# A change to a kernel

A Trainium2 kernel in Tile. Each change is traced through the code before it is run; then its result is given, and at the end why.

## The inputs

From the reference program:

~~~python
D_MODEL = 2048
BATCH = 1
SEQ = 256
DEPTH = 1
MIX_WIDTH = D_MODEL
ATTN_WIDTH = MIX_WIDTH // 2
CONV_WIDTH = MIX_WIDTH - ATTN_WIDTH
DIFF_HEAD_DIM = 64
DIFF_V_DIM = 2 * DIFF_HEAD_DIM
N_DIFF_HEADS = ATTN_WIDTH // DIFF_V_DIM
IN_COLS = 3 * ATTN_WIDTH + 2 * CONV_WIDTH
CONV_KERNEL = 31
D_FF = 5632
ROPE_THETA = 10000.0
Q_BLOCK = 128
RMS_EPS = 1e-6
LN_EPS = 1e-5
FFN_RESIDUAL_WEIGHT = 0.5
N_MOD = 9
POS_OFFSET_MAX = 1024
kernel_name = 'hybrid_diffattn_conformer_macaron_block'
_drawn_inputs = setup_inputs
def setup_inputs(seed: int = 0) -> dict:
    key = jax.random.key(seed)
    ks = jax.random.split(key, 32)
    f32 = jnp.float32
    D, F, L = D_MODEL, D_FF, DEPTH
    def nrm(k, shape, s):
        return jax.random.normal(k, shape, f32) * s
    gate_offset = jnp.repeat(jnp.tile(jnp.array([0.0, 0.0, 1.0], f32), 3), D)
    positions = (jnp.arange(SEQ, dtype=jnp.int32)[None, :]
                 + jax.random.randint(ks[2], (BATCH, 1), 0, POS_OFFSET_MAX, dtype=jnp.int32))
    return {
        'x': nrm(ks[0], (BATCH, SEQ, D), 1.0),
        'c': nrm(ks[1], (BATCH, D), 1.0),
        'positions': positions,
        'w_ada': nrm(ks[3], (L, D, N_MOD * D), 0.1 * D ** -0.5),
        'b_ada': nrm(ks[4], (L, N_MOD * D), 0.02) + gate_offset,
        'ffn1_norm': 1.0 + nrm(ks[5], (L, D), 0.02),
        'ffn1_w_gu': nrm(ks[6], (L, D, 2 * F), D ** -0.5),
        'ffn1_w_down': nrm(ks[7], (L, F, D), F ** -0.5),
        'mix_norm': 1.0 + nrm(ks[8], (L, D), 0.02),
        'w_in': nrm(ks[9], (L, D, IN_COLS), D ** -0.5),
        'q_norm': 1.0 + nrm(ks[10], (L, DIFF_HEAD_DIM), 0.02),
        'k_norm': 1.0 + nrm(ks[11], (L, DIFF_HEAD_DIM), 0.02),
        'lambda_q1': nrm(ks[12], (L, DIFF_HEAD_DIM), 0.1),
        'lambda_k1': nrm(ks[13], (L, DIFF_HEAD_DIM), 0.1),
        'lambda_q2': nrm(ks[14], (L, DIFF_HEAD_DIM), 0.1),
        'lambda_k2': nrm(ks[15], (L, DIFF_HEAD_DIM), 0.1),
        'subln': 1.0 + nrm(ks[16], (L, DIFF_V_DIM), 0.02),
        'conv_w': nrm(ks[17], (L, CONV_KERNEL, CONV_WIDTH), CONV_KERNEL ** -0.5),
        'conv_b': nrm(ks[18], (L, CONV_WIDTH), 0.02),
        'conv_ln_g': 1.0 + nrm(ks[19], (L, CONV_WIDTH), 0.02),
        'conv_ln_b': nrm(ks[20], (L, CONV_WIDTH), 0.02),
        'w_out': nrm(ks[21], (L, MIX_WIDTH, D), MIX_WIDTH ** -0.5),
        'ffn2_norm': 1.0 + nrm(ks[22], (L, D), 0.02),
        'ffn2_w_gu': nrm(ks[23], (L, D, 2 * F), D ** -0.5),
        'ffn2_w_down': nrm(ks[24], (L, F, D), F ** -0.5),
    }
def setup_inputs(seed=0):
    import zlib
    import numpy as np
    out = dict(_drawn_inputs(seed))
    spreads = {}
    factors = {'ffn1_norm': 5.569,
     'mix_norm': 3.45,
     'q_norm': 6.116,
     'k_norm': 6.576,
     'lambda_q2': 200.0,
     'subln': 155.055,
     'conv_b': 14.206,
     'conv_ln_g': 179.092,
     'conv_ln_b': 186.564,
     'ffn2_norm': 29.802,
     'lambda_q1': 3.284}
    for name, (base, spread) in spreads.items():
        noise = np.random.default_rng([zlib.crc32(name.encode()), seed]).standard_normal(out[name].shape)
        drawn = base * np.exp(spread * noise) if base else spread * noise
        out[name] = __import__('jax').numpy.asarray(drawn.astype(out[name].dtype))
    for name, factor in factors.items():
        out[name] = (out[name] * factor).astype(out[name].dtype)
    return out
~~~

## The kernel

This version passes the check below.

~~~python
from collections import deque
from contextlib import ExitStack, nullcontext
import numpy as np
import concourse.bass as bass
import concourse.tile as tile
from concourse import mybir
from concourse._compat import with_exitstack
F32 = mybir.dt.float32
F32R = mybir.dt.float32r
BF16 = mybir.dt.bfloat16
I32 = mybir.dt.int32
AF = mybir.ActivationFunctionType
ALU = mybir.AluOpType
AX = mybir.AxisListType
P = 128
D = 2048
S = 256
NT = 2
KT = 16
F = 5632
NCH = 22
NFT = 44
H = 8
DH = 64
CK = 31
UNITS = 3
ADA_OUT = 0.8
PRE = 3
DVE_COLS = 4
TAPS = 7
RMS_EPS = 1e-6
LN_EPS = 1e-5
LAM_INIT = 0.8 - 0.6 * float(np.exp(-0.3 * 0))
NEG = -1e30
_COLS = {}
def _cols():
    pos = 0
    for name, n in (("bada", 144), ("n1", 16), ("nm", 16), ("n2", 16), ("convw", 8 * CK), ("convb", 8),
                    ("lng", 8), ("lnb", 8), ("subln", 1), ("qn", DH), ("kn", DH), ("lam", 4 * DH),
                    ("inv", 32), ("ident", P), ("mask", P)):
        _COLS[name] = (pos, n)
        pos += n
    return pos
NCOLS = _cols()
@with_exitstack
def block_kernel(ctx: ExitStack, tc: tile.TileContext, x_in, c_in, pos_in, w_ada, small, w_gu1, w_dn1,
                 w_in, w_out, w_gu2, w_dn2, out):
    nc = tc.nc
    const = ctx.enter_context(tc.tile_pool(name="const", bufs=1))
    blkp = ctx.enter_context(tc.tile_pool(name="blkp", bufs=32))
    rawp = ctx.enter_context(tc.tile_pool(name="rawp", bufs=4))
    whp = ctx.enter_context(tc.tile_pool(name="whp", bufs=4))
    wlp = ctx.enter_context(tc.tile_pool(name="wlp", bufs=4))
    tmpp = ctx.enter_context(tc.tile_pool(name="tmpp", bufs=6))
    smp = ctx.enter_context(tc.tile_pool(name="smp", bufs=8))
    dramp = ctx.enter_context(tc.tile_pool(name="dramp", bufs=1, space=bass.MemoryType.DRAM))
    accp = ctx.enter_context(tc.tile_pool(name="accp", bufs=6, space=bass.MemoryType.PSUM))
    tpp = ctx.enter_context(tc.tile_pool(name="tpp", bufs=2, space=bass.MemoryType.PSUM))
    uid = [0]
    def nm(s):
        uid[0] += 1
        return f"{s}_{uid[0]}"
    def blk(shape, dtype=F32):
        return blkp.tile(shape, dtype, tag="blk", name=nm("blk"))
    def tmp(shape, dtype=F32):
        return tmpp.tile(shape, dtype, tag="tmp", name=nm("tmp"))
    def sm(shape, tag="sm"):
        return smp.tile(shape, F32, tag=tag, name=nm(tag))
    def acc_tile(shape=(P, 512)):
        return accp.tile(list(shape), F32, tag="acc", name=nm("acc"))
    def tp_tile(shape=(P, 512)):
        return tpp.tile(list(shape), F32, tag="tp", name=nm("tp"))
    c_bc = const.tile([P, D], F32, name="c_bc")
    c_row = [blk([1, 1024]) for _ in range(2)]
    ones_r = tmp([1, P])
    nc.gpsimd.memset(ones_r, 1.0)
    for i in range(2):
        nc.sync.dma_start(out=c_row[i], in_=c_in[:, i * 1024:(i + 1) * 1024])
        for j in range(2):
            pc = acc_tile()
            nc.tensor.matmul(pc, ones_r, c_row[i][:, j * 512:(j + 1) * 512], start=True, stop=True)
            o = (2 * i + j) * 512
            nc.scalar.activation(out=c_bc[:, o:o + 512], in_=pc, func=AF.Silu)
    cst = const.tile([P, NCOLS], F32, name="cst")
    pos_i = const.tile([P, NT], I32, name="pos_i")
    def col(name):
        p0, n = _COLS[name]
        return cst[:, p0:p0 + n]
    ident = col("ident")
    identb = const.tile([P, P], BF16, name="identb")
    maskb = const.tile([P, P], BF16, name="maskb")
    half = const.tile([P, 8], F32, name="half")
    nc.gpsimd.memset(half, -0.5)
    def rstd_of(ss, n, count, eps):
        nc.vector.tensor_scalar(out=ss, in0=ss, scalar1=1.0 / count, scalar2=eps, op0=ALU.mult, op1=ALU.add)
        nc.gpsimd.tensor_tensor(out=ss, in0=ss, in1=half[:, :n], op=ALU.pow)
    bg = deque()
    def fill(n):
        while n > 0 and bg:
            bg.popleft()()
            n -= 1
    def drain():
        while bg:
            bg.popleft()()
    ada_cols = {}
    def ada(j):
        g = j // 8
        if j % 8 == 0:
            ada_cols[g] = const.tile([P, 8], F32, name=f"ada{g}")
        raw = rawp.tile([P, D], F32, tag="raw", name=nm("raw"))
        nc.sync.dma_start(out=raw, in_=w_ada[j])
        nc.vector.tensor_tensor_reduce(out=raw, in0=raw, in1=c_bc, scale=1.0, scalar=0.0, op0=ALU.mult,
                                       op1=ALU.add, accum_out=ada_cols[g][:, j % 8:j % 8 + 1])
        if j % 2 == 1:
            p0, o = _COLS["bada"][0] + j - 1, j % 8 - 1
            nc.vector.tensor_add(out=ada_cols[g][:, o:o + 2], in0=ada_cols[g][:, o:o + 2], in1=cst[:, p0:p0 + 2])
    ada_next = [0]
    credit = [0.0]
    def ada_until(j):
        while ada_next[0] < j:
            ada(ada_next[0])
            ada_next[0] += 1
    def ada_share(r, limit):
        credit[0] += r
        while credit[0] >= 1.0:
            credit[0] -= 1.0
            if ada_next[0] < limit:
                ada(ada_next[0])
                ada_next[0] += 1
    mods = {}
    scales = const.tile([P, 3 * KT], F32, name="scales")
    def modulation(base, k, norm):
        if (base, k) not in mods:
            j = base + 2 * k
            a = ada_cols[j // 8]
            G = scales[:, base // 3 + k:base // 3 + k + 1]
            nc.vector.scalar_tensor_tensor(out=G, in0=a[:, j % 8:j % 8 + 1], scalar=1.0, in1=col(norm)[:, k:k + 1],
                                           op0=ALU.add, op1=ALU.mult)
            mods[base, k] = (G, a[:, j % 8 + 1:j % 8 + 2])
        return mods[base, k]
    def gate(base, scale):
        g = sm([P, KT], "gate")
        for i in range(2):
            nc.vector.tensor_scalar(out=g[:, 8 * i:8 * i + 8], in0=ada_cols[base // 8 + i], scalar1=scale,
                                    scalar2=None, op0=ALU.mult)
        tp = tp_tile()
        nc.tensor.transpose(tp[:KT, :P], g, ident)
        row = tmp([KT, P])
        nc.scalar.copy(out=row, in_=tp[:KT, :P])
        line = dramp.tile([KT, P], F32, name=nm("gate_line"))
        nc.sync.dma_start(out=line, in_=row)
        res = []
        for pr in range(2):
            b = blk([P, 2, 512])
            src = line[8 * pr:8 * pr + 8, :].rearrange("k p -> (k p)").partition_broadcast(P)
            nc.sync.dma_start(out=b.rearrange("p a b -> p (a b)"), in_=src)
            res += [b[:, 0, :], b[:, 1, :]]
        return res
    def w_tile(src, held=False):
        raw = rawp.tile([P, 4, 512], F32, tag="raw", name=nm("raw"))
        nc.sync.dma_start(out=raw, in_=src.rearrange("p (k n) -> p k n", k=4))
        parts = []
        for h in range(2):
            hi = blk([P, 2, 512], F32R) if held else whp.tile([P, 2, 512], F32R, tag="whi", name=nm("whi"))
            nc.scalar.copy(out=hi, in_=raw[:, 2 * h:2 * h + 2, :])
            lo = blk([P, 2, 512], F32R) if held else wlp.tile([P, 2, 512], F32R, tag="wlo", name=nm("wlo"))
            nc.vector.tensor_sub(out=lo, in0=raw[:, 2 * h:2 * h + 2, :], in1=hi.bitcast(F32))
            parts.append((hi, lo))
        return lambda j: (parts[j // 2][0][:, j % 2, :], parts[j // 2][1][:, j % 2, :])
    def mm3(acc, a, w, start, stop):
        ah, al = a
        wh, wl = w
        nc.tensor.matmul(acc, ah, wh, start=start, stop=False)
        nc.tensor.matmul(acc, ah, wl, start=False, stop=False)
        nc.tensor.matmul(acc, al, wh, start=False, stop=stop)
    def mm_tile(accs, w, act, k0, start, stop, ts=(0, 1)):
        for j in range(4):
            for t in ts:
                mm3(accs[t], act(k0 + j, t), w(j), start and j == 0, stop and j == 3)
    def split_from_psum(tp, hi, lo):
        nc.scalar.copy(out=hi, in_=tp)
        nc.vector.tensor_sub(out=lo, in0=tp, in1=hi.bitcast(F32))
    x = []
    def square_sum(n, t, dst, vec=False):
        q = tmp([P, 512])
        if vec:
            nc.vector.tensor_tensor_reduce(out=q, in0=x[n][:, t, :], in1=x[n][:, t, :], scale=1.0, scalar=0.0,
                                           op0=ALU.mult, op1=ALU.add, accum_out=dst[:, t, n:n + 1])
            return
        nc.scalar.activation(out=q, in_=x[n][:, t, :], func=AF.Square, accum_out=dst[:, t, n:n + 1])
    class Norm:
        def __init__(self, base, norm, ss_, dve_cols=2):
            self.base, self.norm, self.ss, self.dve_cols = base, norm, ss_, dve_cols
            self.r = [None] * NT
            self.hh, self.hl = [None] * 4, [None] * 4
            self.done = set()
        def rstd(self, t):
            r = sm([P, 1], "rstd")
            nc.vector.tensor_reduce(out=r, in_=self.ss[:, t, :], axis=AX.X, op=ALU.add)
            rstd_of(r, 1, D, RMS_EPS)
            self.r[t] = r
        def begin(self, kb, t, vec):
            if self.r[t] is None:
                self.rstd(t)
            if self.hh[kb] is None:
                self.hh[kb], self.hl[kb] = blk([P, 4, S], F32R), blk([P, 4, S], F32R)
            xn = tmp([P, 512])
            if vec:
                nc.vector.tensor_scalar(out=xn, in0=x[kb][:, t, :], scalar1=self.r[t], scalar2=None, op0=ALU.mult)
            else:
                nc.scalar.activation(out=xn, in_=x[kb][:, t, :], func=AF.Identity, scale=self.r[t])
            tp = tp_tile((P, 4, P))
            for j in range(4):
                nc.tensor.transpose(tp[:, j, :], xn[:, j * P:(j + 1) * P], ident)
            return tp, tmp([P, 4, P])
        def tile(self, st_, kb, t, j):
            tp, hf = st_
            G, SH = modulation(self.base, 4 * kb + j, self.norm)
            hi = self.hh[kb][:, j, t * P:(t + 1) * P]
            nc.vector.tensor_scalar(out=hf[:, j, :], in0=tp[:, j, :], scalar1=G, scalar2=SH, op0=ALU.mult,
                                    op1=ALU.add)
            nc.scalar.copy(out=hi, in_=hf[:, j, :])
            self.last = nc.vector.tensor_sub(out=self.hl[kb][:, j, t * P:(t + 1) * P], in0=hf[:, j, :],
                                             in1=hi.bitcast(F32))
        def piece(self, kb, t, fine=False):
            if (kb, t) in self.done:
                return
            self.done.add((kb, t))
            st_ = self.begin(kb, t, fine)
            if fine:
                for j in range(4):
                    self.tile(st_, kb, t, j)
                return
            tp, hf = st_
            hi = self.hh[kb][:, :, t * P:(t + 1) * P]
            lo = self.hl[kb][:, :, t * P:(t + 1) * P]
            for j in range(4):
                G, SH = modulation(self.base, 4 * kb + j, self.norm)
                if j < self.dve_cols:
                    nc.vector.tensor_scalar(out=hf[:, j, :], in0=tp[:, j, :], scalar1=G, scalar2=SH, op0=ALU.mult,
                                            op1=ALU.add)
                else:
                    nc.scalar.activation(out=hf[:, j, :], in_=tp[:, j, :], func=AF.Identity, scale=G, bias=SH)
            nc.scalar.copy(out=hi, in_=hf)
            nc.vector.tensor_sub(out=lo, in0=hf, in1=hi.bitcast(F32))
        def act(self, k, t):
            sl_ = (slice(None), k % 4, slice(t * P, (t + 1) * P))
            return self.hh[k // 4][sl_], self.hl[k // 4][sl_]
    HOLD = 3
    HOLD_DN = 2
    def ffn(st, w_gu, w_dn, gate_base, ada_a, ada_b, nxt, n_a2):
        base = st.base
        act = st.act
        parts = [None] * NCH
        last_part = [None]
        def stage_a(c, w, accs, ts):
            mm_tile(accs, w, act, 0, True, True, ts)
            if parts[c] is None:
                parts[c] = blk([P, NT, 512])
            for t in ts:
                last_part[0] = nc.scalar.copy(out=parts[c][:, t, :], in_=accs[t])
        def pieces(after=None):
            for kb in range(1, 4 if after else 3):
                if ada_next[0] >= base + 8 * kb + 8:
                    with tc.issue_after(after.ins) if after else nullcontext():
                        for t in range(NT):
                            st.piece(kb, t)
        if not st.done:
            sts = [st.begin(0, t, True) for t in range(NT)]
            accs, ws = [[acc_tile() for _ in range(NT)] for _ in range(3)], []
            for j in range(4):
                ada_until(base + 2 * j + 2)
                if j < 3:
                    ws.append(w_tile(w_gu[j, 0], True))
                for t in range(NT):
                    st.done.add((0, t))
                    st.tile(sts[t], 0, t, j)
            for j in range(4):
                for c in range(3):
                    for t in range(NT):
                        mm3(accs[c][t], act(j, t), ws[c](j), j == 0, j == 3)
            for c in range(3):
                parts[c] = blk([P, NT, 512])
                for t in range(NT):
                    nc.scalar.copy(out=parts[c][:, t, :], in_=accs[c][t])
        else:
            first = [(c, w_tile(w_gu[c, 0], c > 0), [acc_tile() for _ in range(NT)]) for c in range(3)]
            for t in range(NT):
                for c, w, accs in first:
                    stage_a(c, w, accs, (t,))
            with tc.issue_after(st.last.ins):
                ada_share(ada_a[0] * 3, ada_a[1])
        for c in range(3, NCH):
            w = w_tile(w_gu[c, 0])
            stage_a(c, w, [acc_tile() for _ in range(NT)], (0, 1))
            ada_share(ada_a[0], ada_a[1])
            pieces()
        start_of = [1] * NCH
        for c in range(3, 3 + n_a2):
            ada_until(base + 16)
            pieces(last_part[0])
            w = w_tile(w_gu[c, 1])
            accs = [acc_tile() for _ in range(NT)]
            mm_tile(accs, w, act, 4, True, True)
            for t in range(NT):
                nc.vector.tensor_add(out=parts[c][:, t, :], in0=accs[t], in1=parts[c][:, t, :])
            ada_share(ada_a[0], ada_a[1])
            start_of[c] = 2
        aT = [None] * NCH
        def finish(c, accs):
            p = parts[c]
            tp = tp_tile((P, 2, S))
            for t in range(NT):
                nc.vector.tensor_add(out=p[:, t, :], in0=accs[t], in1=p[:, t, :])
                nc.scalar.activation(out=p[:, t, :256], in_=p[:, t, :256], func=AF.Silu)
                nc.vector.tensor_mul(out=p[:, t, 256:], in0=p[:, t, :256], in1=p[:, t, 256:])
                for i in range(2):
                    nc.tensor.transpose(tp[:, i, t * P:(t + 1) * P], p[:, t, 256 + i * P:256 + (i + 1) * P], ident)
            a = blk([P, 2, 2, S], F32R)
            split_from_psum(tp, a[:, 0], a[:, 1])
            aT[c] = a
        groups = [[0, 1, 2]] + [[c] for c in range(3, NCH)]
        pend = []
        for g in groups:
            accs = {c: [acc_tile() for _ in range(NT)] for c in g}
            for pc in range(start_of[g[0]], 4):
                ada_until(base + 8 * pc + 8)
                pieces(last_part[0])
                for c in g:
                    w = w_tile(w_gu[c, pc])
                    mm_tile(accs[c], w, act, 4 * pc, pc == start_of[c], pc == 3)
                    if len(g) > 1:
                        ada_share(ada_a[0], ada_a[1])
                        pieces(last_part[0])
                    else:
                        ada_share(ada_b[0], ada_b[1])
                    if pc == start_of[c]:
                        while pend:
                            finish(*pend.pop(0))
            for c in g:
                pend.append((c, accs[c]))
        def a_act(k, t):
            a = aT[k // 2]
            return a[:, 0, k % 2, t * P:(t + 1) * P], a[:, 1, k % 2, t * P:(t + 1) * P]
        gbc = None
        def evac(n, accs, ts=(0, 1)):
            for t in ts:
                m = tmp([P, 512])
                nc.vector.tensor_mul(out=m, in0=accs[t], in1=gbc[n])
                nc.vector.tensor_add(out=x[n][:, t, :], in0=x[n][:, t, :], in1=m)
                if nxt is None:
                    nc.sync.dma_start(out=out[t * P:(t + 1) * P, n * 512:(n + 1) * 512], in_=x[n][:, t, :])
                else:
                    square_sum(n, t, nxt.ss)
        prev = None
        for n in range(4):
            accs = [acc_tile() for _ in range(NT)]
            held = []
            for pc in range(11):
                hold = n == 3 and pc >= 11 - HOLD_DN
                w = w_tile(w_dn[n, pc], hold and pc == 10)
                ada_share(ada_b[0], ada_b[1])
                if hold:
                    held.append((pc, w))
                    continue
                mm_tile(accs, w, a_act, 4 * pc, pc == 0, pc == 10)
                if pc == 0:
                    while pend:
                        finish(*pend.pop(0))
                    if prev is not None:
                        evac(*prev)
                        prev = None
                if n == 0 and pc == 6 and nxt is norm_m:
                    attention_constants()
                if n == 0 and pc == 2:
                    ada_until(gate_base + 16)
                    gbc = gate(gate_base, 0.5)
            if held:
                if nxt is not None:
                    ada_until(nxt.base + 32)
                for t in range(NT):
                    for pc, w in held:
                        mm_tile(accs, w, a_act, 4 * pc, pc == 0, pc == 10, (t,))
                    evac(n, accs, (t,))
                    if nxt is not None:
                        nxt.piece(0, t, True)
            prev = (n, accs)
    gcs = {}
    nlam = const.tile([P, 1], F32, name="nlam")
    sl = const.tile([P, 1], F32, name="sl")
    lsum = const.tile([P, 2], F32, name="lsum")
    def attention_constants():
        nc.vector.tensor_copy(out=identb, in_=ident)
        nc.vector.tensor_copy(out=maskb, in_=col("mask"))
        pos_f = const.tile([P, NT], F32, name="pos_f")
        nc.vector.tensor_copy(out=pos_f, in_=pos_i)
        ang = const.tile([P, NT, 32], F32, name="ang")
        for t in range(NT):
            nc.vector.tensor_scalar(out=ang[:, t, :], in0=col("inv"), scalar1=pos_f[:, t:t + 1], scalar2=None,
                                    op0=ALU.mult)
        trig = tmp([P, 2, NT, 32])
        two_pi = 2.0 * np.pi
        pieces, rest = [], two_pi
        for bits in (5, 13, 21):
            v = float(np.floor(rest * 2.0 ** bits) / 2.0 ** bits)
            pieces.append(v)
            rest -= v
        pieces.append(float(np.float32(rest)))
        magic = 1.5 * 2.0 ** 23
        for i, (quarter, shift) in enumerate(((0.25, np.pi / 2), (0.0, 0.0))):
            kq = tmp([P, NT, 32])
            nc.vector.tensor_scalar(out=kq, in0=ang, scalar1=1.0 / two_pi, scalar2=quarter, op0=ALU.mult, op1=ALU.add)
            nc.vector.tensor_scalar(out=kq, in0=kq, scalar1=magic, scalar2=None, op0=ALU.add)
            nc.vector.tensor_scalar(out=kq, in0=kq, scalar1=-magic, scalar2=None, op0=ALU.add)
            r = trig[:, i]
            src = ang
            for v in pieces:
                nc.vector.scalar_tensor_tensor(out=r, in0=kq, scalar=-v, in1=src, op0=ALU.mult, op1=ALU.add)
                src = r
            if shift:
                nc.vector.tensor_scalar(out=r, in0=r, scalar1=shift, scalar2=None, op0=ALU.add)
            nc.vector.tensor_scalar(out=r, in0=r, scalar1=3.1415925, scalar2=-3.1415925, op0=ALU.min, op1=ALU.max)
        nc.scalar.activation(out=trig, in_=trig, func=AF.Sin)
        for name, sc in (("qn", 0.125), ("kn", 1.0)):
            g = col(name)
            gc = const.tile([P, NT, DH], F32, name=f"gc_{name}")
            gs = const.tile([P, NT, DH], F32, name=f"gs_{name}")
            for t in range(NT):
                for h2 in range(2):
                    o = slice(32 * h2, 32 * h2 + 32)
                    r = slice(32 - 32 * h2, 64 - 32 * h2)
                    nc.vector.scalar_tensor_tensor(out=gc[:, t, o], in0=trig[:, 0, t, :], scalar=sc, in1=g[:, o],
                                                   op0=ALU.mult, op1=ALU.mult)
                    nc.vector.scalar_tensor_tensor(out=gs[:, t, o], in0=trig[:, 1, t, :], scalar=sc if h2 else -sc,
                                                   in1=g[:, r], op0=ALU.mult, op1=ALU.mult)
            gcs[name] = (gc, gs)
        lam_p = col("lam")
        for i in range(2):
            lt = tmp([P, DH])
            nc.vector.tensor_tensor_reduce(out=lt, in0=lam_p[:, 2 * i * DH:(2 * i + 1) * DH],
                                           in1=lam_p[:, (2 * i + 1) * DH:(2 * i + 2) * DH], scale=1.0, scalar=0.0,
                                           op0=ALU.mult, op1=ALU.add, accum_out=lsum[:, i:i + 1])
        nc.vector.tensor_scalar(out=sl, in0=col("subln"), scalar1=1.0 - LAM_INIT, scalar2=None, op0=ALU.mult)
    norm1 = Norm(0, "n1", sm([P, NT, 4], "ss"))
    norm_m = Norm(48, "nm", sm([P, NT, 4], "ss"), DVE_COLS)
    norm2 = Norm(96, "n2", sm([P, NT, 4], "ss"))
    for n in range(4):
        b = blk([P, NT, 512])
        nc.sync.dma_start(out=b, in_=x_in[:, n * 512:(n + 1) * 512].rearrange("(t p) n -> p t n", p=P))
        x.append(b)
        for t in range(NT):
            square_sum(n, t, norm1.ss, t == 1)
    nc.sync.dma_start(out=cst, in_=small)
    nc.sync.dma_start(out=pos_i, in_=pos_in)
    ffn(norm1, w_gu1, w_dn1, 32, (0.78, 32), (0.67, 96), norm_m, 5)
    st = norm_m
    act = st.act
    upad = [None] * 4
    ytile = [blk([P, 4, S]) for _ in range(2)]
    def conv_tap(cc, i, j):
        ct = 2 * cc + i
        y = ytile[ct // 4][:, ct % 4, :]
        p0 = _COLS["convw"][0] + ct * CK + j
        w = cst[:, p0:p0 + 1]
        u = upad[cc][:, i, j:j + S]
        if j == 0:
            b0 = _COLS["convb"][0] + ct
            nc.scalar.activation(out=y, in_=u, func=AF.Identity, scale=w, bias=cst[:, b0:b0 + 1])
        else:
            nc.vector.scalar_tensor_tensor(out=y, in0=u, scalar=w, in1=y, op0=ALU.mult, op1=ALU.add)
    def conv_chunk(cc, accs):
        tp = tp_tile((P, 2, S))
        for t in range(NT):
            sg = tmp([P, 256])
            nc.scalar.activation(out=sg, in_=accs[t][:, 256:], func=AF.Sigmoid)
            u = tmp([P, 256])
            nc.vector.tensor_mul(out=u, in0=accs[t][:, :256], in1=sg)
            for i in range(2):
                nc.tensor.transpose(tp[:, i, t * P:(t + 1) * P], u[:, i * P:(i + 1) * P], ident)
        ub = blk([P, 2, S + CK - 1])
        nc.gpsimd.memset(ub[:, :, :CK - 1], 0.0)
        nc.scalar.copy(out=ub[:, :, CK - 1:], in_=tp)
        upad[cc] = ub
        for j in range(CK):
            for i in range(2):
                bg.append(lambda i=i, j=j: conv_tap(cc, i, j))
    qT, kz, vv, rq_of = {}, {}, {}, {}
    def qk_chunk(name, g, accs):
        gc, gs = gcs["qn" if name == "q" else "kn"]
        if name == "q":
            dst = blk([P, 4, S])
            qT[g] = dst
        else:
            dst = [blk([P, 4, S]) for _ in range(2)]
            nc.gpsimd.memset(dst[0][DH:, :, :], 0.0)
            nc.gpsimd.memset(dst[1][:DH, :, :], 0.0)
            kz[g] = dst
        for t in range(NT):
            a3 = accs[t].rearrange("p (h d) -> p h d", d=DH)
            sq = tmp([P, 8, DH])
            rs = sm([P, 8], "rs8")
            for i in range(8):
                nc.scalar.activation(out=sq[:, i, :], in_=a3[:, i, :], func=AF.Square, accum_out=rs[:, i:i + 1])
            rstd_of(rs, 8, DH, RMS_EPS)
            if name == "q":
                rq_of[g, t] = rs
            A = tmp([P, 8, DH])
            nc.vector.tensor_mul(out=A, in0=a3, in1=gc[:, t, :].unsqueeze(1).to_broadcast([P, 8, DH]))
            B = tmp([P, 8, DH])
            for h2 in range(2):
                o = slice(32 * h2, 32 * h2 + 32)
                r = slice(32 - 32 * h2, 64 - 32 * h2)
                nc.vector.tensor_mul(out=B[:, :, o], in0=a3[:, :, r],
                                     in1=gs[:, t, o].unsqueeze(1).to_broadcast([P, 8, 32]))
            nc.vector.tensor_add(out=A, in0=A, in1=B)
            if name == "k":
                for i in range(8):
                    nc.scalar.activation(out=A[:, i, :], in_=A[:, i, :], func=AF.Identity, scale=rs[:, i:i + 1])
            tp = tp_tile((P, 4, P))
            Af = A.rearrange("p h d -> p (h d)")
            for i in range(4):
                nc.tensor.transpose(tp[:, i, :], Af[:, i * P:(i + 1) * P], ident)
            ts = slice(t * P, (t + 1) * P)
            if name == "q":
                nc.scalar.copy(out=dst[:, :, ts], in_=tp)
            else:
                nc.scalar.copy(out=dst[0][:DH, :, ts], in_=tp[:DH])
                nc.scalar.copy(out=dst[1][DH:, :, ts], in_=tp[DH:])
    def v_chunk(g, accs):
        v = blk([P, NT, 512])
        for t in range(NT):
            nc.scalar.copy(out=v[:, t, :], in_=accs[t])
        vv[g] = v
    mh, ml = [None] * 4, [None] * 4
    avs = {}
    aTs_of = {}
    def attn_probs(g, qb, hh_):
        nk = qb + 1
        sc = acc_tile((P, 2, S))
        for m in range(2):
            for kb in range(nk):
                o = sc[:, m, kb * P:(kb + 1) * P]
                nc.tensor.matmul(o, qT[g][:, hh_, qb * P:(qb + 1) * P], kz[g][m][:, hh_, kb * P:(kb + 1) * P],
                                 start=True, stop=kb != qb)
                if kb == qb:
                    nc.tensor.matmul(o, identb, maskb, start=False, stop=True)
        nmax = sm([P, 2], "nmax")
        nc.vector.tensor_reduce(out=nmax, in_=sc[:, :, :nk * P], axis=AX.X, op=ALU.max, negate=True)
        rq = rq_of[g, qb][:, 2 * hh_:2 * hh_ + 2]
        nc.vector.tensor_mul(out=nmax, in0=nmax, in1=rq)
        pr = tmp([P, 2, S])
        sums = sm([P, 2], "sums")
        for m in range(2):
            nc.scalar.activation(out=pr[:, m, :nk * P], in_=sc[:, m, :nk * P], func=AF.Exp, bias=nmax[:, m:m + 1],
                                 scale=rq[:, m:m + 1], accum_out=sums[:, m:m + 1])
        nc.vector.reciprocal(out=sums, in_=sums)
        nc.vector.tensor_mul(out=sums[:, 1:2], in0=sums[:, 1:2], in1=nlam)
        nc.scalar.activation(out=pr[:, 1, :nk * P], in_=pr[:, 1, :nk * P], func=AF.Identity, scale=sums[:, 1:2])
        nc.vector.scalar_tensor_tensor(out=pr[:, 0, :nk * P], in0=pr[:, 0, :nk * P], scalar=sums[:, 0:1],
                                       in1=pr[:, 1, :nk * P], op0=ALU.mult, op1=ALU.add)
        tp = tp_tile((P, 2, P))
        for kb in range(nk):
            nc.tensor.transpose(tp[:, kb, :], pr[:, 0, kb * P:(kb + 1) * P], ident)
        if hh_ == 0:
            aTs_of[g, qb] = blk([P, 4, 2, P])
        nc.scalar.copy(out=aTs_of[g, qb][:, hh_, :nk, :], in_=tp[:, :nk, :])
    def attn_av(g, qb, hh_):
        nk = qb + 1
        aTs = aTs_of[g, qb][:, hh_]
        if hh_ == 0:
            avs[(g, qb)] = acc_tile((P, 4, P))
        av = avs[(g, qb)]
        for kb in range(nk):
            nc.tensor.matmul(av[:, hh_, :], aTs[:, kb, :], vv[g][:, kb, hh_ * P:(hh_ + 1) * P],
                             start=kb == 0, stop=kb == nk - 1)
        if hh_ == 3:
            sq = tmp([P, 4, P])
            rs = sm([P, 4], "rs4")
            for i in range(4):
                nc.scalar.activation(out=sq[:, i, :], in_=av[:, i, :], func=AF.Square, accum_out=rs[:, i:i + 1])
            rstd_of(rs, 4, 2 * DH, RMS_EPS)
            on = tmp([P, 4, P])
            for i in range(4):
                nc.scalar.activation(out=on[:, i, :], in_=av[:, i, :], func=AF.Identity, scale=rs[:, i:i + 1])
            tp2 = tp_tile((P, 4, P))
            for i in range(4):
                nc.tensor.transpose(tp2[:, i, :], on[:, i, :], ident)
            if mh[g] is None:
                mh[g], ml[g] = blk([P, 4, S], F32R), blk([P, 4, S], F32R)
            ts = slice(qb * P, (qb + 1) * P)
            hi = mh[g][:, :, ts]
            nc.scalar.activation(out=hi, in_=tp2, func=AF.Identity, scale=sl)
            nc.vector.scalar_tensor_tensor(out=ml[g][:, :, ts], in0=tp2, scalar=sl, in1=hi.bitcast(F32),
                                           op0=ALU.mult, op1=ALU.subtract)
    def conv_ln():
        ones = tmp([P, 1])
        nc.gpsimd.memset(ones, 1.0 / 1024.0)
        def channel_mean(src):
            m = tp_tile((P, NT))
            for t in range(NT):
                for ct in range(8):
                    nc.tensor.matmul(m[:, t:t + 1], src[ct // 4][:, ct % 4, t * P:(t + 1) * P], ones,
                                     start=ct == 0, stop=ct == 7)
            return m
        def spread(v):
            r = tp_tile((P, S))
            for t in range(NT):
                nc.tensor.transpose(r[:, t * P:(t + 1) * P], v[:, t:t + 1].to_broadcast([P, P]), ident)
            return r
        mv = sm([P, NT], "rv")
        nc.vector.tensor_copy(out=mv, in_=channel_mean(ytile))
        mean = spread(mv)
        sqs = []
        for b in range(2):
            nc.vector.tensor_sub(out=ytile[b], in0=ytile[b], in1=mean.unsqueeze(1).to_broadcast([P, 4, S]))
            q = blk([P, 4, S])
            nc.scalar.activation(out=q, in_=ytile[b], func=AF.Square)
            sqs.append(q)
        rv = sm([P, NT], "rv")
        nc.vector.tensor_scalar(out=rv, in0=channel_mean(sqs), scalar1=LN_EPS, scalar2=None, op0=ALU.add)
        nc.gpsimd.tensor_tensor(out=rv, in0=rv, in1=half[:, :NT], op=ALU.pow)
        rs = spread(rv)
        for b in range(2):
            nc.vector.tensor_mul(out=ytile[b], in0=ytile[b], in1=rs.unsqueeze(1).to_broadcast([P, 4, S]))
            g0, b0 = _COLS["lng"][0] + 4 * b, _COLS["lnb"][0] + 4 * b
            for i in range(4):
                nc.scalar.activation(out=ytile[b][:, i, :], in_=ytile[b][:, i, :], func=AF.Silu,
                                     scale=cst[:, g0 + i:g0 + i + 1], bias=cst[:, b0 + i:b0 + i + 1])
            mh[2 + b], ml[2 + b] = blk([P, 4, S], F32R), blk([P, 4, S], F32R)
            nc.scalar.copy(out=mh[2 + b], in_=ytile[b])
            nc.vector.tensor_sub(out=ml[2 + b], in0=ytile[b], in1=mh[2 + b].bitcast(F32))
    kinds = [("q", 0), ("k", 0), ("q", 1), ("k", 1), ("v", 0), ("v", 1)]
    probs, avq = deque(), deque()
    def finish_mix(ci, accs):
        if ci < 4:
            conv_chunk(ci, accs)
            return
        kind, g = kinds[ci - 4]
        if kind == "v":
            v_chunk(g, accs)
            avq.extend((g, qb, h_) for qb in range(2) for h_ in range(4))
        else:
            qk_chunk(kind, g, accs)
            if kind == "k":
                if g == 0:
                    nc.scalar.activation(out=lsum, in_=lsum, func=AF.Exp)
                    nc.vector.tensor_sub(out=nlam, in0=lsum[:, 1:2], in1=lsum[:, 0:1])
                    nc.vector.tensor_scalar(out=nlam, in0=nlam, scalar1=-LAM_INIT, scalar2=None, op0=ALU.add)
                probs.extend((g, qb, h_) for qb in range(2) for h_ in range(4))
    pend = []
    first = [(c, w_tile(w_in[c, 0], c > 0), [acc_tile() for _ in range(NT)]) for c in range(HOLD)]
    for t in range(NT):
        for c, w, accs in first:
            mm_tile(accs, w, act, 0, True, False, (t,))
    for ci in range(10):
        p0 = 1 if ci < HOLD else 0
        accs = first[ci][2] if ci < HOLD else [acc_tile() for _ in range(NT)]
        for pc in range(p0, 4):
            for t in range(NT):
                st.piece(pc, t)
            w = w_tile(w_in[ci, pc], ci == 0 and pc <= PRE)
            mm_tile(accs, w, act, 4 * pc, pc == 0, pc == 3)
            if pc == p0:
                while pend:
                    finish_mix(*pend.pop(0))
            fill(TAPS)
            for _ in range(UNITS):
                if probs:
                    attn_probs(*probs.popleft())
                if avq:
                    attn_av(*avq.popleft())
        pend.append((ci, accs))
    while pend:
        finish_mix(*pend.pop(0))
    while probs:
        attn_probs(*probs.popleft())
    drain()
    while avq:
        attn_av(*avq.popleft())
    conv_ln()
    gbc = gate(80, 1.0)
    def m_act(k, t):
        return mh[k // 4][:, k % 4, t * P:(t + 1) * P], ml[k // 4][:, k % 4, t * P:(t + 1) * P]
    def evac_out(n, accs, ts=(0, 1)):
        for t in ts:
            m = tmp([P, 512])
            nc.vector.tensor_mul(out=m, in0=accs[t], in1=gbc[n])
            nc.vector.tensor_add(out=x[n][:, t, :], in0=x[n][:, t, :], in1=m)
            square_sum(n, t, norm2.ss)
    accs = {}
    def out_tile(n, pc, start, stop, held=False):
        w = w_tile(w_out[n, pc], held)
        if start:
            accs[n] = [acc_tile() for _ in range(NT)]
        if held:
            return w
        mm_tile(accs[n], w, m_act, 4 * pc, start, stop)
        ada_share(ADA_OUT, 112)
    for pc in range(4):
        for n in range(3):
            out_tile(n, pc, pc == 0, pc == 3)
    held = []
    out_tile(3, 0, True, False)
    for pc in range(1, 4):
        held.append((pc, out_tile(3, pc, False, False, True)))
    for n in range(3):
        evac_out(n, accs[n])
    ada_until(104)
    for t in range(NT):
        for pc, w in held:
            mm_tile(accs[3], w, m_act, 4 * pc, False, pc == 3, (t,))
        evac_out(3, accs[3], (t,))
        norm2.piece(0, t, True)
    ffn(norm2, w_gu2, w_dn2, 128, (0.78, 128), (0.5, 144), None, 3)
def _f(a):
    return np.ascontiguousarray(a)
def _layout(inputs):
    g = {k: np.asarray(v) for k, v in inputs.items()}
    def cols(v, n):
        return v.reshape(n, P).T
    order = []
    for sh, sc, gt in ((0, 1, 2), (3, 4, 5), (6, 7, 8)):
        for k in range(KT):
            order += [(sc, k), (sh, k)]
        order += [(gt, k) for k in range(KT)]
    rows = [m * KT + k for m, k in order]
    w_ada = g["w_ada"][0].T.reshape(144, P, D)[rows]
    b_ada = g["b_ada"][0].reshape(144, P)[rows].T
    def rep(v):
        return np.broadcast_to(v.reshape(1, -1), (P, v.size))
    inv = (10000.0 ** (-np.arange(0, DH, 2, dtype=np.float64) / DH)).astype(np.float32)
    mask = np.where(np.arange(P)[None, :] <= np.arange(P)[:, None], 0.0, NEG).astype(np.float32)
    conv_w = g["conv_w"][0].T.reshape(8, P, CK).transpose(1, 0, 2).reshape(P, 8 * CK)
    parts = {
        "bada": b_ada, "n1": cols(g["ffn1_norm"][0], 16), "nm": cols(g["mix_norm"][0], 16),
        "n2": cols(g["ffn2_norm"][0], 16), "convw": conv_w, "convb": cols(g["conv_b"][0], 8),
        "lng": cols(g["conv_ln_g"][0], 8), "lnb": cols(g["conv_ln_b"][0], 8), "subln": cols(g["subln"][0], 1),
        "qn": rep(g["q_norm"][0]), "kn": rep(g["k_norm"][0]),
        "lam": rep(np.concatenate([g["lambda_q1"][0], g["lambda_k1"][0], g["lambda_q2"][0], g["lambda_k2"][0]])),
        "inv": rep(inv), "ident": np.eye(P, dtype=np.float32), "mask": mask,
    }
    small = np.concatenate([parts[n] for n in _COLS], axis=1)
    def tiles(w, cols_list):
        k = w.shape[0]
        w4 = w.reshape(k // 512, 4, P, -1)
        res = np.empty((len(cols_list), k // 512, P, 4, 512), w.dtype)
        for i, cl in enumerate(cols_list):
            o = 0
            for a, b in cl:
                res[i, :, :, :, o:o + b - a] = w4[..., a:b].transpose(0, 2, 1, 3)
                o += b - a
        return res.reshape(len(cols_list), k // 512, P, 2048)
    gu = [[(256 * c, 256 * c + 256), (F + 256 * c, F + 256 * c + 256)] for c in range(NCH)]
    dn = [[(512 * n, 512 * n + 512)] for n in range(4)]
    wi = [[(3072 + 256 * c, 3328 + 256 * c), (4096 + 256 * c, 4352 + 256 * c)] for c in range(4)]
    for m, hg in ((0, 0), (1, 0), (0, 1), (1, 1), (2, 0), (2, 1)):
        wi.append([(1024 * m + 512 * hg, 1024 * m + 512 * hg + 512)])
    return {
        "x": _f(g["x"][0]), "c": _f(g["c"]), "positions": _f(g["positions"][0].reshape(NT, P).T),
        "w_ada": _f(w_ada), "small": _f(small),
        "w_gu1": tiles(g["ffn1_w_gu"][0], gu), "w_dn1": tiles(g["ffn1_w_down"][0], dn),
        "w_in": tiles(g["w_in"][0], wi), "w_out": tiles(g["w_out"][0], dn),
        "w_gu2": tiles(g["ffn2_w_gu"][0], gu), "w_dn2": tiles(g["ffn2_w_down"][0], dn),
    }
def kernel(**inputs):
    import concourse.bacc as bacc
    from concourse.bass_utils import run_bass_kernel_spmd
    nc = bacc.Bacc("TRN2", target_bir_lowering=False, num_devices=1, dynamic_dma_scratch_size=1024)
    arrays, args = {}, []
    for name, a in _layout(inputs).items():
        arrays[f"in_{name}_dram"] = a
        args.append(nc.dram_tensor(f"in_{name}_dram", a.shape, mybir.dt.from_np(a.dtype), kind="ExternalInput").ap())
    o = nc.dram_tensor("out_0_dram", (S, D), F32, kind="ExternalOutput").ap()
    with tile.TileContext(nc) as tc:
        block_kernel(tc, *args, o)
    r = run_bass_kernel_spmd(nc, [arrays], core_ids=[0])
    return r.results[0]["out_0_dram"].reshape(1, S, D)
~~~

## The check

Each version is built for the chip and then run in the instruction-level simulator with its race detector on. The run must end, and the outputs must be finite and agree with the reference within bounds. A version can fail by a data race, a semaphore race, a deadlock, NaN or inf, wrong values, a read of memory that it has not written, or a refusal by the build. The simulator fills memory that was never written with NaN and refuses most reads of bytes that still belong to an earlier tile. Tile gives a tile its slot at its first write; tiles of one tag take their slots in the order in which the code first writes them, while other ready work may be reordered; a deadlock over slots is found when the kernel is built.

## Change 1, to the kernel above

~~~diff
--- before.py
+++ after.py
@@ -27,6 +27,8 @@
 ADA_OUT = 0.8
 PRE = 3
 DVE_COLS = 4
+AHEAD = 3
+EXT = (1,) * 3 + (2,) * 3 + (3,) * 5
 TAPS = 7
 RMS_EPS = 1e-6
 LN_EPS = 1e-5
@@ -35,9 +37,9 @@
 _COLS = {}
 def _cols():
     pos = 0
-    for name, n in (("bada", 144), ("n1", 16), ("nm", 16), ("n2", 16), ("convw", 8 * CK), ("convb", 8),
-                    ("lng", 8), ("lnb", 8), ("subln", 1), ("qn", DH), ("kn", DH), ("lam", 4 * DH),
-                    ("inv", 32), ("ident", P), ("mask", P)):
+    for name, n in (("bada", 144), ("ident", P), ("n1", 16), ("nm", 16), ("n2", 16), ("convw", 8 * CK),
+                    ("convb", 8), ("lng", 8), ("lnb", 8), ("subln", 1), ("qn", DH), ("kn", DH), ("lam", 4 * DH),
+                    ("inv", 32), ("mask", P)):
         _COLS[name] = (pos, n)
         pos += n
     return pos
@@ -132,6 +134,7 @@
     def modulation(base, k, norm):
         if (base, k) not in mods:
             j = base + 2 * k
+            ada_until(j + 2)
             a = ada_cols[j // 8]
             G = scales[:, base // 3 + k:base // 3 + k + 1]
             nc.vector.scalar_tensor_tensor(out=G, in0=a[:, j % 8:j % 8 + 1], scalar=1.0, in1=col(norm)[:, k:k + 1],
@@ -139,6 +142,7 @@
             mods[base, k] = (G, a[:, j % 8 + 1:j % 8 + 2])
         return mods[base, k]
     def gate(base, scale):
+        ada_until(base + 16)
         g = sm([P, KT], "gate")
         for i in range(2):
             nc.vector.tensor_scalar(out=g[:, 8 * i:8 * i + 8], in0=ada_cols[base // 8 + i], scalar1=scale,
@@ -156,27 +160,31 @@
             nc.sync.dma_start(out=b.rearrange("p a b -> p (a b)"), in_=src)
             res += [b[:, 0, :], b[:, 1, :]]
         return res
-    def w_tile(src, held=False):
+    w_dma = [None]
+    def w_tile(src, held=False, ks=(0, 4)):
+        k0, n = ks[0], ks[1] - ks[0]
         raw = rawp.tile([P, 4, 512], F32, tag="raw", name=nm("raw"))
-        nc.sync.dma_start(out=raw, in_=src.rearrange("p (k n) -> p k n", k=4))
-        parts = []
-        for h in range(2):
+        w_dma[0] = nc.sync.dma_start(out=raw[:, :n, :], in_=src.rearrange("p (k n) -> p k n", k=4)[:, k0:k0 + n, :])
+        views = {}
+        for h in range(0, n, 2):
+            m = min(2, n - h)
             hi = blk([P, 2, 512], F32R) if held else whp.tile([P, 2, 512], F32R, tag="whi", name=nm("whi"))
-            nc.scalar.copy(out=hi, in_=raw[:, 2 * h:2 * h + 2, :])
+            nc.scalar.copy(out=hi[:, :m, :], in_=raw[:, h:h + m, :])
             lo = blk([P, 2, 512], F32R) if held else wlp.tile([P, 2, 512], F32R, tag="wlo", name=nm("wlo"))
-            nc.vector.tensor_sub(out=lo, in0=raw[:, 2 * h:2 * h + 2, :], in1=hi.bitcast(F32))
-            parts.append((hi, lo))
-        return lambda j: (parts[j // 2][0][:, j % 2, :], parts[j // 2][1][:, j % 2, :])
+            nc.vector.tensor_sub(out=lo[:, :m, :], in0=raw[:, h:h + m, :], in1=hi[:, :m, :].bitcast(F32))
+            for j in range(m):
+                views[k0 + h + j] = (hi[:, j, :], lo[:, j, :])
+        return lambda j: views[j]
     def mm3(acc, a, w, start, stop):
         ah, al = a
         wh, wl = w
         nc.tensor.matmul(acc, ah, wh, start=start, stop=False)
         nc.tensor.matmul(acc, ah, wl, start=False, stop=False)
         nc.tensor.matmul(acc, al, wh, start=False, stop=stop)
-    def mm_tile(accs, w, act, k0, start, stop, ts=(0, 1)):
-        for j in range(4):
+    def mm_tile(accs, w, act, k0, start, stop, ts=(0, 1), ks=(0, 4)):
+        for j in range(*ks):
             for t in ts:
-                mm3(accs[t], act(k0 + j, t), w(j), start and j == 0, stop and j == 3)
+                mm3(accs[t], act(k0 + j, t), w(j), start and j == ks[0], stop and j == ks[1] - 1)
     def split_from_psum(tp, hi, lo):
         nc.scalar.copy(out=hi, in_=tp)
         nc.vector.tensor_sub(out=lo, in0=tp, in1=hi.bitcast(F32))
@@ -248,41 +256,45 @@
             return self.hh[k // 4][sl_], self.hl[k // 4][sl_]
     HOLD = 3
     HOLD_DN = 2
-    def ffn(st, w_gu, w_dn, gate_base, ada_a, ada_b, nxt, n_a2):
+    def ffn(st, w_gu, w_dn, gate_base, ada_a, ada_b, nxt, n_a2, n_a3):
         base = st.base
         act = st.act
         parts = [None] * NCH
         last_part = [None]
-        def stage_a(c, w, accs, ts):
-            mm_tile(accs, w, act, 0, True, True, ts)
+        def stage_a(c, w, accs, ts, n=4):
+            mm_tile(accs, w, act, 0, True, True, ts, (0, n))
             if parts[c] is None:
                 parts[c] = blk([P, NT, 512])
             for t in ts:
                 last_part[0] = nc.scalar.copy(out=parts[c][:, t, :], in_=accs[t])
         def pieces(after=None):
-            for kb in range(1, 4 if after else 3):
+            for kb in range(1, 4 if after and not any(e < 4 for e in ext) else 3):
                 if ada_next[0] >= base + 8 * kb + 8:
                     with tc.issue_after(after.ins) if after else nullcontext():
                         for t in range(NT):
                             st.piece(kb, t)
+        begun = 4 * bool(st.done)
+        ext = [4] * NCH
         if not st.done:
             sts = [st.begin(0, t, True) for t in range(NT)]
-            accs, ws = [[acc_tile() for _ in range(NT)] for _ in range(3)], []
-            for j in range(4):
-                ada_until(base + 2 * j + 2)
-                if j < 3:
-                    ws.append(w_tile(w_gu[j, 0], True))
-                for t in range(NT):
-                    st.done.add((0, t))
-                    st.tile(sts[t], 0, t, j)
-            for j in range(4):
-                for c in range(3):
-                    for t in range(NT):
-                        mm3(accs[c][t], act(j, t), ws[c](j), j == 0, j == 3)
-            for c in range(3):
-                parts[c] = blk([P, NT, 512])
-                for t in range(NT):
-                    nc.scalar.copy(out=parts[c][:, t, :], in_=accs[c][t])
+            ws = []
+            for c in range(NCH + AHEAD):
+                if c < NCH:
+                    ext[c] = EXT[c] if c < len(EXT) else 4
+                    while begun < ext[c]:
+                        with tc.issue_after(w_dma[0].ins) if c else nullcontext():
+                            ada_until(base + 2 * begun + 2)
+                        for t in range(NT):
+                            st.done.add((0, t))
+                            st.tile(sts[t], 0, t, begun)
+                        begun += 1
+                    ws.append(w_tile(w_gu[c, 0], False, (0, ext[c])))
+                    with tc.issue_after(w_dma[0].ins):
+                        ada_share(ada_a[0] * ext[c] / 4, ada_a[1])
+                if c >= AHEAD:
+                    cc = c - AHEAD
+                    stage_a(cc, ws[cc], [acc_tile() for _ in range(NT)], (0, 1), ext[cc])
+                    pieces()
         else:
             first = [(c, w_tile(w_gu[c, 0], c > 0), [acc_tile() for _ in range(NT)]) for c in range(3)]
             for t in range(NT):
@@ -290,22 +302,33 @@
                     stage_a(c, w, accs, (t,))
             with tc.issue_after(st.last.ins):
                 ada_share(ada_a[0] * 3, ada_a[1])
-        for c in range(3, NCH):
-            w = w_tile(w_gu[c, 0])
-            stage_a(c, w, [acc_tile() for _ in range(NT)], (0, 1))
-            ada_share(ada_a[0], ada_a[1])
-            pieces()
-        start_of = [1] * NCH
+            for c in range(3, NCH):
+                w = w_tile(w_gu[c, 0])
+                stage_a(c, w, [acc_tile() for _ in range(NT)], (0, 1))
+                ada_share(ada_a[0], ada_a[1])
+                pieces()
+        def segments(c, first, last):
+            left = [(0, (ext[c], 4))] if first == 0 and ext[c] < 4 else []
+            return left + [(pc, (0, 4)) for pc in range(max(first, 1), last)]
+        start_of = [0] * NCH
         for c in range(3, 3 + n_a2):
-            ada_until(base + 16)
+            upto = 2 if c < 3 + n_a2 - n_a3 else 3
+            ada_until(base + 8 * upto)
+            if nxt is norm_m and c == 3:
+                with tc.issue_after(w_dma[0].ins):
+                    nc.sync.dma_start(out=cst[:, first_cols:], in_=small[:, first_cols:])
+                    nc.sync.dma_start(out=pos_i, in_=pos_in)
             pieces(last_part[0])
-            w = w_tile(w_gu[c, 1])
             accs = [acc_tile() for _ in range(NT)]
-            mm_tile(accs, w, act, 4, True, True)
+            seg = segments(c, 0, upto)
+            for i, (pc, ks) in enumerate(seg):
+                w = w_tile(w_gu[c, pc], False, ks)
+                mm_tile(accs, w, act, 4 * pc, i == 0, i == len(seg) - 1, (0, 1), ks)
+            ext[c] = 4
             for t in range(NT):
                 nc.vector.tensor_add(out=parts[c][:, t, :], in0=accs[t], in1=parts[c][:, t, :])
             ada_share(ada_a[0], ada_a[1])
-            start_of[c] = 2
+            start_of[c] = upto
         aT = [None] * NCH
         def finish(c, accs):
             p = parts[c]
@@ -323,18 +346,19 @@
         pend = []
         for g in groups:
             accs = {c: [acc_tile() for _ in range(NT)] for c in g}
-            for pc in range(start_of[g[0]], 4):
+            for i, (pc, ks) in enumerate(segments(g[0], start_of[g[0]], 4)):
                 ada_until(base + 8 * pc + 8)
                 pieces(last_part[0])
                 for c in g:
-                    w = w_tile(w_gu[c, pc])
-                    mm_tile(accs[c], w, act, 4 * pc, pc == start_of[c], pc == 3)
+                    w = w_tile(w_gu[c, pc], False, ks)
+                    mm_tile(accs[c], w, act, 4 * pc, i == 0, pc == 3, (0, 1), ks)
+                    ext[c] = 4
                     if len(g) > 1:
                         ada_share(ada_a[0], ada_a[1])
                         pieces(last_part[0])
                     else:
                         ada_share(ada_b[0], ada_b[1])
-                    if pc == start_of[c]:
+                    if i == 0:
                         while pend:
                             finish(*pend.pop(0))
             for c in g:
@@ -373,7 +397,6 @@
                 if n == 0 and pc == 6 and nxt is norm_m:
                     attention_constants()
                 if n == 0 and pc == 2:
-                    ada_until(gate_base + 16)
                     gbc = gate(gate_base, 0.5)
             if held:
                 if nxt is not None:
@@ -450,9 +473,9 @@
         x.append(b)
         for t in range(NT):
             square_sum(n, t, norm1.ss, t == 1)
-    nc.sync.dma_start(out=cst, in_=small)
-    nc.sync.dma_start(out=pos_i, in_=pos_in)
-    ffn(norm1, w_gu1, w_dn1, 32, (0.78, 32), (0.67, 96), norm_m, 5)
+    first_cols = _COLS["nm"][0]
+    nc.sync.dma_start(out=cst[:, :first_cols], in_=small[:, :first_cols])
+    ffn(norm1, w_gu1, w_dn1, 32, (0.78, 32), (0.74, 100), norm_m, 8, 2)
     st = norm_m
     act = st.act
     upad = [None] * 4
@@ -711,7 +734,7 @@
             mm_tile(accs[3], w, m_act, 4 * pc, False, pc == 3, (t,))
         evac_out(3, accs[3], (t,))
         norm2.piece(0, t, True)
-    ffn(norm2, w_gu2, w_dn2, 128, (0.78, 128), (0.5, 144), None, 3)
+    ffn(norm2, w_gu2, w_dn2, 128, (0.78, 128), (0.5, 144), None, 3, 0)
 def _f(a):
     return np.ascontiguousarray(a)
 def _layout(inputs):
~~~

### Trace

1. Hunks, in order.
   - Constants `AHEAD = 3` and `EXT` (eleven entries: 1,1,1,2,2,2,3×5).
   - `_cols`: `ident` moves to follow `bada`.
   - `modulation` and `gate` call `ada_until` themselves.
   - `w_tile` takes `ks`, fills part of `raw`, `whi` and `wlo`, and records `w_dma[0]`. `mm_tile` takes `ks`.
   - `ffn`: `stage_a` gets `n`; `pieces` gets a limit by `ext`; the first branch becomes a staggered loop over 25 steps (tags raw, whi, wlo, acc, blk, tp, tmp).
   - The second pass uses `segments`, and the rest of `cst` and `pos_i` is loaded there. The group loop uses `segments`.
   - The `ada_until` before `gate` goes. Only 288 columns of `cst` are loaded at the start. Call arguments change.

2. Columns. The first load covers `bada` 144 + `ident` 128 + `n1` 16 = 288 = `_COLS["nm"][0]`. Host side, `np.concatenate([parts[n] for n in _COLS], axis=1)` follows the same dictionary, so the order agrees. Who reads columns past 288 before the second load at `c == 3` of the second pass? Up to there `ada` reads `bada`, `modulation` reads `n1` and transposes read `ident`. `nm` is first read by `nxt.piece(0, t, True)` at the end of the down product, and `qn`, `mask`, `inv` and `pos_i` by `attention_constants()` at `pc == 6`. All come later in code, so Tile gives them the dependency. `first_cols` is assigned before `ffn` is called, so the closure finds it. Closed.

3. `w_tile` by hand.
   - `ks=(0,1)`: n=1, h=0, m=1, one hi and one lo; `views[0]`.
   - `ks=(0,3)`: h=0 m=2, then h=2 m=1; views 0..2.
   - `ks=(1,4)`: k0=1, n=3, source rows 1..3 into raw 0..2, views 1..3.
   - `ks=(3,4)`: `views[3]`.

   Is an unwritten half read? `raw[:, h:h + m, :]` stays below n, and views exist only for written j, so no. `mm_tile` asks `w(j)` for `range(*ks)`: the same keys. start falls on the first j of the first segment and stop on the last j of the last; for n=1 the first of the three matmuls in `mm3` starts and the third stops. Each t has its own acc tile, so no second group clears another's has_written bits, the hazard the Trainium skill's page "PSUM — Partial Sum Buffer" describes.

4. The staggered loop and ada counts. At c=0 `ada_until(2)` runs and tile j=0 is written. Credit rises 0.195 for c=0..2 (0.585). At c=3 `ada_until(4)`, tile 1; credit 0.975. c=4: 1.365, ada_next 5. c=6: `ada_until(6)`, tile 2, then next 7. c=8: next 8; c=9: next 9. At c=11 ext is 4 and tile 3 is written. `stage_a(cc)` reads k below `ext[cc]`, and those tiles were written at a step not after cc. Reads are covered.

5. Both tp slots (`bufs=2`) are held by `sts` from c=0 until tile 3 at c=11. Does `pieces()` ask for a third before that, behind which a blk write and then `parts` would stick? It needs `ada_next[0] >= 16` for kb=1. Continuing: next is 10 at c=11, 11, 12, none at c=14, 13 at c=15, 14, 15, none at c=18, 16 at c=19. The first `piece(1, t)` is at c=19, eight steps after tp is freed. The two hf tiles use two of six tmp slots meanwhile, and nothing else in the loop takes tmp. Closed by the count.

6. whi and wlo have 4 slots, yet with AHEAD=3 up to four chunks of two slots each are requested before `stage_a(c-3)` is written. Is that a cycle? hi of c waits for matmuls of chunk c-2, whose code comes at step c+1. Those need acc (6 slots, chunk c-5 copied out), hi/lo of c-2, and kb0 tiles from earlier steps. None needs hi of c, and slots are granted at the first write while other ready work proceeds. Each tag's first writes follow chunk order, and no chunk's matmul waits for a later chunk's acc.

7. raw has 4 slots, in order w(c), ada of step c, w(c+1). w(c) is freed after hi and lo of c, hence after matmuls of c-2. Take ada 15 at c=19: the entries before it are w(17), ada 14, w(18), w(19). Ada 14 is freed by its reduction alone, so a slot arrives. Then hh[1] is written, and parts(17), next in blk order, follows. Matmuls of 16 and before do not need parts(17). No cycle. The `issue_after(w_dma[0].ins)` edges put ada DMAs behind an earlier weight DMA on the same sync queue, agreeing with the raw order.

8. blk: 32 slots. At the end of stage A: x 4, parts 22, kb0 2, kb1 2 = 30; kb2 makes 32. kb3 needs two more, and kb0 is still needed by short chunks. Can kb3 be written too early in order? `pieces` gives range to 3 only while any ext is below 4. The second pass sets c=3..10 to 4; then group [0,1,2] runs segment (0,(1,4)) and sets 0, 1 and 2. After chunk 2's matmuls are written, kb0's last reader exists and kb3 can take its two slots. The call after chunk 0 or 1 still stops at kb2. Total 32 again. The two `c_row` blks were freed at the start.

9. Second pass. n_a2=8, n_a3=2: c=3..8 upto 2; c=9,10 upto 3. c=3: segments (0,(2,4)),(1,(0,4)); piece 1 exists, ada_next is 18. c=9: ext 3, segments (0,(3,4)), 1, 2; `ada_until(24)` then `pieces` writes kb2 before its matmuls. c=10 likewise. Each result is added to `parts[c]`, and `start_of` is set to upto.

10. Groups. [0,1,2]: `segments(0, 0, 4)` gives (0,(1,4)), 1, 2, 3; the list is built once, and ext of 1 and 2 equals that of 0, so one ks suits all. c=3: pc 2,3. c=9: pc 3 only, i==0 and pc==3, so start and stop fall in the same tile. c=11: `start_of` 0, ext 4, so pc 1..3. Each chunk covers all 16 k tiles once. Before the matmuls of pc=3, `pieces` has written kb3. Chunk 3's acc waits on `finish` of 0..2, written after its matmuls, but `finish` reads only earlier accs and its blk comes from parts freed by transposes, so it proceeds.

11. The second `ffn`: `norm2.done` is filled, the else branch runs, ext all 4, n_a3=0, upto 2 for c=3..5, otherwise pc 1..3: the former ranges. The old `range(3, NCH)` loop sits under else.

12. `gate(32)`, `gate(80)` and `gate(128)` call `ada_until(base + 16)` first; the share limit of 100 only brings ada 96..99 earlier, with bada loaded. `modulation`'s call does nothing where pieces are guarded. No operand changes engine or memory: DMAs go DRAM to SBUF, and hi slices keep their dtype views. Space grows by no tag.

13. No fault remains. The riskiest access is hh[3]/hl[3] into kb0's slots, closed by `not any(e < 4 for e in ext)`; next is the held tp pair, closed by the ada count reaching 16 only at c=19. The residue of doubt is in slot scheduling with weights requested beyond their pool. The forecast is a pass.

Verdict before the run: it passes the check (chance of passing: 84 in 100).

### Result

The version passed the check.

## Why change 1 passed

A near version deadlocked:

~~~text
DeadlockException: Deadlock detected!
Tile blk_332_1514 (needed by I-1532, InstTensorCopy from kernel.py::248) is waiting for a slot of tag 'blk' of pool 'blkp' (bufs=32); all of that tag's slots are held by blk_102_387, blk_109_413, blk_115_436, blk_11_116, blk_122_463, blk_128_486, blk_134_509, blk_141_535, blk_147_558, blk_14_122, blk_156_615, blk_164_654, blk_173_697, blk_17_128, blk_182_740, blk_189_764, blk_190_765, blk_20_134, blk_24_146, blk_25_147, blk_301_1349, blk_302_1350, blk_40_197, blk_46_214, blk_52_231, blk_58_248, blk_64_265, blk_70_282, blk_77_302, blk_83_319, blk_89_336, blk_95_353.
[cut]
~~~

From that version to this one (the hunks that bear on the fault; 8 others are left out):

~~~diff
--- before.py
+++ after.py
@@ -28,5 +28,6 @@
 PRE = 3
 DVE_COLS = 4
-EXT = (1,) * 10 + (2,) * 8
+AHEAD = 3
+EXT = (1,) * 3 + (2,) * 3 + (3,) * 5
 TAPS = 7
 RMS_EPS = 1e-6
@@ -265,5 +269,5 @@
                 last_part[0] = nc.scalar.copy(out=parts[c][:, t, :], in_=accs[t])
         def pieces(after=None):
-            for kb in range(1, 4 if after else 3):
+            for kb in range(1, 4 if after and not any(e < 4 for e in ext) else 3):
                 if ada_next[0] >= base + 8 * kb + 8:
                     with tc.issue_after(after.ins) if after else nullcontext():
@@ -304,15 +313,21 @@
         start_of = [0] * NCH
         for c in range(3, 3 + n_a2):
-            ada_until(base + 16)
+            upto = 2 if c < 3 + n_a2 - n_a3 else 3
+            ada_until(base + 8 * upto)
+            if nxt is norm_m and c == 3:
+                with tc.issue_after(w_dma[0].ins):
+                    nc.sync.dma_start(out=cst[:, first_cols:], in_=small[:, first_cols:])
+                    nc.sync.dma_start(out=pos_i, in_=pos_in)
             pieces(last_part[0])
             accs = [acc_tile() for _ in range(NT)]
-            seg = segments(c, 0, 2)
+            seg = segments(c, 0, upto)
             for i, (pc, ks) in enumerate(seg):
                 w = w_tile(w_gu[c, pc], False, ks)
                 mm_tile(accs, w, act, 4 * pc, i == 0, i == len(seg) - 1, (0, 1), ks)
+            ext[c] = 4
             for t in range(NT):
                 nc.vector.tensor_add(out=parts[c][:, t, :], in0=accs[t], in1=parts[c][:, t, :])
             ada_share(ada_a[0], ada_a[1])
-            start_of[c] = 2
+            start_of[c] = upto
         aT = [None] * NCH
         def finish(c, accs):
@@ -338,4 +353,5 @@
                     w = w_tile(w_gu[c, pc], False, ks)
                     mm_tile(accs[c], w, act, 4 * pc, i == 0, pc == 3, (0, 1), ks)
+                    ext[c] = 4
                     if len(g) > 1:
                         ada_share(ada_a[0], ada_a[1])
@@ -459,7 +474,7 @@
         for t in range(NT):
             square_sum(n, t, norm1.ss, t == 1)
-    nc.sync.dma_start(out=cst, in_=small)
-    nc.sync.dma_start(out=pos_i, in_=pos_in)
-    ffn(norm1, w_gu1, w_dn1, 32, (0.78, 32), (0.67, 96), norm_m, 5)
+    first_cols = _COLS["nm"][0]
+    nc.sync.dma_start(out=cst[:, :first_cols], in_=small[:, :first_cols])
+    ffn(norm1, w_gu1, w_dn1, 32, (0.78, 32), (0.74, 100), norm_m, 8, 2)
     st = norm_m
     act = st.act
~~~

The tightest place is `blk` (bufs=32) when `hh[3]` and `hl[3]` are first written: 4 `x`, 22 `parts` and the pairs for kb 0, 1 and 2 make 32. Tile grants a slot only once an earlier tile's readers are done, so no reader of kb0 may itself have to wait for kb3; the safe order has all of them earlier in the code.

The near version's 32 holders fit that sum. The waiting `blk_332_1514` is likely `hh[3]`, first written by `nc.scalar.copy(out=hi, in_=hf)`; the message names no such tile. There `EXT` made 18 chunks short, `n_a2` of 5 finished only 3..7, and `pieces` went to kb3 with no test of `ext`. Chunks 8..17 still needed kb0, in groups after [0,1,2]. Those three chunks hold all six `acc` slots and need kb3, so the circle closes.

Here `EXT` has 11 entries, `n_a2` of 8 finishes 3..10, and group [0,1,2] runs its kb0 remainder first. `ext[c] = 4` records each, and `not any(e < 4 for e in ext)` keeps kb3 back until then. The rule comes from the code and the stated slot order; the message confirms the wait and its 32 holders, while the rest of the circle is read from the code. Either repair alone: not run.

On a chip. No chip run of this version is shown, and a pass in the simulator leaves that open.

The trace in hindsight. Step 8 decided it, with the sum 30, then 32, and the `ext` guard; step 13 ranks that access first. Step 5 says "nothing else in the loop takes tmp": `pieces()` at c=19 calls `begin`, which takes two `tmp` tiles for each t. Its conclusion stands, as tile 3 is written at c=11. Step 7 says "parts(17), next in blk order": `hl[1]` comes between `hh[1]` and `parts(17)`. The credit recount agrees: `ada_next` reaches 16 at c=19 and 18 after c=21. The pass settles the doubt of step 13 about weights requested beyond their pool, for the build and simulator.

To carry over. When a change leaves part of a block's work for later in a full slot pool, list every remaining reader of that block in code order, and check that all of them precede the first write of the tile that needs its slots.
